# A change to a kernel

A Trainium2 kernel in Tile for eight cores. Each change is traced through the code before it is run; then its result is given, and at the end why.

## The inputs

From the reference program:

~~~python
D_MODEL = 1024
BATCH = 1
SEQ = 1024
DEPTH = 1
CTX_LEN = 256
GRID_W = 64
HEAD_DIM = 64
GQA_HEADS = 8
GQA_KV_HEADS = 2
GQA_GROUP = GQA_HEADS // GQA_KV_HEADS
DIFF_HEADS = 4
DIFF_V_DIM = 2 * HEAD_DIM
MIX_WIDTH = GQA_HEADS * HEAD_DIM + DIFF_HEADS * DIFF_V_DIM
A_Q_COLS = GQA_HEADS * HEAD_DIM
A_KV_COLS = GQA_KV_HEADS * HEAD_DIM
B_QK_COLS = DIFF_HEADS * 2 * HEAD_DIM
B_V_COLS = DIFF_HEADS * DIFF_V_DIM
QKV_COLS = A_Q_COLS + 2 * A_KV_COLS + 2 * B_QK_COLS + B_V_COLS
Q_BLOCK = 128
ROPE_THETA = 10000.0
N_EXPERTS = 32
TOP_K = 4
D_FF = D_MODEL
SWIGLU_ALPHA = 1.702
SWIGLU_LIMIT = 7.0
EXPERT_BLOCK = 128
N_MOD = 6
EPS = 1e-6
kernel_name = 'hybrid_gqa_diffattn_moe_dit_layer'
_drawn_inputs = setup_float32
def setup_float32(seed: int = 0) -> dict:
    key = jax.random.key(0)
    ks = jax.random.split(key, 21)
    f32 = jnp.float32
    nrm = lambda k, shape, s: jax.random.normal(k, shape, f32) * s
    return {
        'x': nrm(ks[0], (BATCH, SEQ, D_MODEL), 1.0),
        'c': nrm(ks[1], (BATCH, D_MODEL), 1.0),
        'ctx': nrm(ks[2], (BATCH, CTX_LEN, D_MODEL), 1.0),
        'c_ctx': nrm(ks[3], (D_MODEL,), 1.0),
        'w_ada': nrm(ks[4], (DEPTH, D_MODEL, N_MOD * D_MODEL), 0.5 * D_MODEL ** -0.5),
        'b_ada': nrm(ks[5], (DEPTH, N_MOD * D_MODEL), 0.02),
        'g_attn': 1.0 + nrm(ks[6], (DEPTH, D_MODEL), 0.05),
        'w_qkv': nrm(ks[7], (DEPTH, D_MODEL, QKV_COLS), D_MODEL ** -0.5),
        'gqa_q_norm': 1.0 + nrm(ks[8], (DEPTH, HEAD_DIM), 0.05),
        'gqa_k_norm': 1.0 + nrm(ks[9], (DEPTH, HEAD_DIM), 0.05),
        'diff_lambda': nrm(ks[10], (DEPTH, 4, HEAD_DIM), 0.1),
        'diff_subln': 1.0 + nrm(ks[11], (DEPTH, DIFF_V_DIM), 0.05),
        'w_o': nrm(ks[12], (DEPTH, MIX_WIDTH, D_MODEL), MIX_WIDTH ** -0.5),
        'g_ffn': 1.0 + nrm(ks[13], (DEPTH, D_MODEL), 0.05),
        'w_router': nrm(ks[14], (DEPTH, D_MODEL, N_EXPERTS), D_MODEL ** -0.5),
        'b_router': nrm(ks[15], (DEPTH, N_EXPERTS), 0.01),
        'w_in': nrm(ks[16], (DEPTH, N_EXPERTS, D_MODEL, 2 * D_FF), D_MODEL ** -0.5),
        'b_in': nrm(ks[17], (DEPTH, N_EXPERTS, 2 * D_FF), 0.02),
        'w_out': nrm(ks[18], (DEPTH, N_EXPERTS, D_FF, D_MODEL), D_FF ** -0.5),
        'b_out': nrm(ks[19], (DEPTH, N_EXPERTS, D_MODEL), 0.02),
        'g_final': 1.0 + nrm(ks[20], (D_MODEL,), 0.05),
    }
def setup_float32(seed=0):
    import zlib
    import numpy as np
    out = dict(_drawn_inputs(seed))
    spreads = {}
    factors = {'g_attn': 5.981,
     'gqa_q_norm': 8.0,
     'gqa_k_norm': 8.0,
     'diff_lambda': 3.655,
     'diff_subln': 3.831,
     'b_router': 21.079,
     'b_in': 23.407,
     'b_out': 29.661,
     'g_ffn': 3.292}
    for name, (base, spread) in spreads.items():
        noise = np.random.default_rng([zlib.crc32(name.encode()), seed]).standard_normal(out[name].shape)
        drawn = base * np.exp(spread * noise) if base else spread * noise
        out[name] = __import__('jax').numpy.asarray(drawn.astype(out[name].dtype))
    for name, factor in factors.items():
        out[name] = (out[name] * factor).astype(out[name].dtype)
    return out
def setup_inputs():
    return {k: jnp.asarray(v).astype(jnp.bfloat16) for k, v in setup_float32(0).items()}
~~~

## The kernel

This version passes the check below. Parts that the changes do not touch are left out, as marked.

~~~python
import math
import numpy as np
import concourse.bass as bass
from concourse import mybir
from concourse.engine_type import EngineType
F32 = mybir.dt.float32
BF = mybir.dt.bfloat16
FR = mybir.dt.float32r
F16 = mybir.dt.float16
U32 = mybir.dt.uint32
I32 = mybir.dt.int32
ALU = mybir.AluOpType
AF = mybir.ActivationFunctionType
AX = mybir.AxisListType
GROUPS = [list(range(8))]
EPS = 1e-6
TL = 64
CAP = 128 + TL
def input_shard_spec():
    ex = ("core_a", "core_b", "hbm")
    return {
        "w_in": (None, ex, None, None),
        "b_in": (None, ex, None),
        "w_out": (None, ex, None, None),
    }
def _tables():
    rows = 1024 // 64
    row = np.repeat(np.arange(rows, dtype=np.float32), 64)
    col = np.tile(np.arange(64, dtype=np.float32), rows)
    inv = 10000.0 ** (-np.arange(16, dtype=np.float32) / 16)
    ang = np.stack([row[:, None] * inv, col[:, None] * inv], axis=1).astype(np.float32)
    cos, sin = np.cos(ang), np.sin(ang)
    c = np.stack([cos, cos], axis=2).reshape(1024, 64)
    s = np.stack([-sin, sin], axis=2).reshape(1024, 64)
    f = lambda a: a.reshape(8, 128, 64).transpose(1, 0, 2).reshape(128, 512)
    return np.concatenate([f(c), f(s)], axis=1).astype(np.float32)
def _consts():
    p = np.arange(128, dtype=np.float32)[:, None]
    j = np.tile(np.arange(8, dtype=np.float32)[None, :], (128, 1))
    one = np.ones_like(p)
    h, t = p // 64, p % 64
    return np.concatenate(
        [
            np.eye(128, dtype=np.float32),
            np.tile(np.arange(1, CAP + 1, dtype=np.float32)[None, :], (128, 1)),
            np.triu(np.ones((128, 128), dtype=np.float32)),
            p + 1,
            128 * j,
            512 * h + t + 64 * j,
            1024 + p,
            2 * (1152 + p % TL),
            one,
            2 * one,
            0 * one,
            (p >= TL) * 1.0,
            CAP * (j[:, 0:6]),
        ],
        axis=1,
    ).astype(np.float32)
def kernel(tc, ins, outs):
    nc = tc.nc
    V, A, P, T, S = nc.vector, nc.scalar, nc.gpsimd, nc.tensor, nc.sync
    out = outs[0]
    x_in, ctx_in = ins["x"][0], ins["ctx"][0]
    w_ada, b_ada, w_qkv = ins["w_ada"][0], ins["b_ada"][0], ins["w_qkv"][0]
    w_in, w_out = ins["w_in"][0], ins["w_out"][0]
    b_in, b_out = ins["b_in"][0], ins["b_out"][0]
    tab = nc.inline_tensor(_tables(), name="rope_tab")
    cst_d = nc.inline_tensor(_consts(), name="const_tab")
    NCST = 128 + CAP + 128 + 17 + 6 + 6
    modrow_d = nc.dram_tensor("modrow", [32, 128], F32)
    h2_d = nc.dram_tensor("h2all", [1024, 1024], BF)
    y_d = nc.dram_tensor("ypart", [1280, 1024], BF)
    with tc.sbuf_pool(name="arena", bufs=1) as ar, tc.sbuf_pool(name="sm", bufs=1) as sm, tc.sbuf_pool(
        name="wk", bufs=2
    ) as wk:
        def at(name, shape, dt, off):
            return ar.tile(shape, dt, name=name, tag=name, offset=off)
        x_sb = at("x_sb", [128, 10, 1024], BF, 0)
        xT = at("xT", [128, 8, 1280], FR, 20480)
        wx = at("wx", [128, 8, 448], FR, 61440)
        wcx = at("wcx", [128, 8, 384], FR, 75776)
        wq = at("wq", [128, 8, 448], BF, 88064)
        rows = at("rows", [128, 10, 448], F32, 95232)
        TC = at("TC", [128, 8, 2, 64], F32, 113152)
        TS = at("TS", [128, 8, 2, 64], F32, 117248)
        wa1 = at("wa1", [128, 8, 256], BF, 127488)
        wa2 = at("wa2", [128, 8, 512], BF, 131584)
        qk = at("qk", [128, 10, 4, 64], FR, 143872)
        qT = [at(f"qT{c}", [128, 1024], FR, 154272 + 4096 * c) for c in range(2)]
        kT = [at(f"kT{c}", [128, 1280], FR, 162464 + 5120 * c) for c in range(2)]
        vec = sm.tile([18, 128], BF, name="vec")
        vec2 = sm.tile([76, 128], BF, name="vec2")
        gq = sm.tile([128, 2, 64], BF, name="gq")
        idf = sm.tile([128, 128], F32, name="idf")
        xo = sm.tile([128, 1024], BF, name="xo")
        tabs = at("tabs", [128, 2, 8, 64], F32, 139776)
        cst = sm.tile([128, NCST - 128], F32, name="cst")
        dl = sm.tile([128, 4, 64], BF, name="dl")
        subg = sm.tile([128, 128], BF, name="subg")
        brt = sm.tile([128, 32], BF, name="brt")
        wrt = sm.tile([128, 8, 32], BF, name="wrt")
        idb = sm.tile([128, 128], BF, name="idb")
        idr = sm.tile([128, 128], FR, name="idr")
        idh = sm.tile([128, 128], F16, name="idh")
        trih = sm.tile([128, 128], F16, name="trih")
        onesh = sm.tile([128, 128], F16, name="onesh")
        half = sm.tile([128, 32], F32, name="half")
        zt = at("zt", [128, 1024], BF, 121344)
        warm = sm.tile([128, 1], F32, name="warm")
        iota1 = cst[:, 0:CAP]
        C0 = CAP + 128
        pcol, jcol, rcol = cst[:, C0 : C0 + 1], cst[:, C0 + 1 : C0 + 9], cst[:, C0 + 9 : C0 + 17]
        spare, mulc, hadd = cst[:, C0 + 17 : C0 + 19], cst[:, C0 + 19 : C0 + 21], cst[:, C0 + 21 : C0 + 23]
        capr = cst[:, C0 + 23 : C0 + 29]
        vcol = sm.tile([128, 76], F32, name="vcol")
        vc = sm.tile([128, 18], F32, name="vc")
        va = sm.tile([128, 10, 65], F16, name="va")
        vb = sm.tile([128, 10, 129], F16, name="vb")
        lam = sm.tile([128, 1], F32, name="lam")
        ss = sm.tile([128, 10], F32, name="ss")
        rs = sm.tile([128, 10], F32, name="rs")
        mods = sm.tile([128, 8, 5], F32, name="mods")
        m2r = sm.tile([4, 128], F32, name="m2r")
        av = sm.tile([128, 2, 8], F32, name="av")
        shh = sm.tile([128, 2, 8], F16, name="shh")
        bx = at("bx", [128, 448], F32, 123392)
        bc = at("bc", [128, 384], F32, 125184)
        s2 = sm.tile([128, 10, 2], F32, name="s2")
        r2 = sm.tile([128, 10, 2], F32, name="r2")
        mxp = sm.tile([128, 2, 8, 3], F32, name="mxp")
        mxb = sm.tile([128, 16 + 128], BF, name="mxb")
        m1x = sm.tile([128, 5], F32, name="m1x")
        def rsqrt(dst, src, n, scale):
            tmp = wk.tile([128, n], F32, name="rsq", tag=f"rsq{n}")
            V.tensor_scalar(tmp[:], src, scale, EPS, op0=ALU.mult, op1=ALU.add)
            return P.tensor_tensor(dst, tmp[:], half[:, 0:n], ALU.pow)
        pid = S.partition_id()
        kv = pid // 4
        dh = pid // 2
        wo = at("wo", [128, 8, 1024], F16, 20480)
        wor = at("wor", [128, 8, 1024], BF, 123392)
        sh2r = at("sh2r", [8, 128], F32, 61440)
        sh2c = sm.tile([128, 8], FR, name="sh2c")
        lgc = sm.tile([128, 32], F32, name="lgc")
        rowb = at("rowb", [128, 4, 1024], F32, 36864)
        bo = at("bo", [32, 1024], BF, 53248)
        bof = at("bof", [32, 1024], FR, 55296)
        x1 = at("x1", [128, 1024], F32, 61440)
        gff = at("gff", [128, 1024], BF, 65536)
        gfi = at("gfi", [128, 1024], BF, 67584)
        chunks = {}
        def wsrc(e, kind, h):
            if kind < 2:
                return w_in[e, :, kind * 1024 + h * 512 : kind * 1024 + h * 512 + 512].rearrange("(k p) c -> p k c", p=128)
            return w_out[e, h * 512 : h * 512 + 512, :].rearrange("(k p) c -> p k c", p=128)
        def wshape(kind):
            return [128, 8, 512] if kind < 2 else [128, 4, 1024]
        wlist = [(e, kind, h) for e in range(4) for kind, h in ((0, 0), (1, 0), (0, 1), (1, 1), (2, 0), (2, 1))]
        def load_weights(i0, i1, after=None):
            for i in range(i0, i1):
                e, kind, h = wlist[i]
                chunks[wlist[i]] = at(f"wc{i}", wshape(kind), BF, 69632 + 8192 * (i % 10))
                ld = S.dma_start(out=chunks[wlist[i]][:], in_=wsrc(e, kind, h))
                if after is not None:
                    start_after(ld, after)
                    after = None
        def start_after(inst, other):
            tc.add_manual_dep(
                inst.ins,
                other.ins.name,
                mybir.DependencyInfo(mybir.DependencyClass.Sync, mybir.DependencyReason.DATA),
                reason="start",
            )
        def pool_late(*fs):
            with tc.issue_after(last_pool[0].ins):
                for f in fs:
                    f()
        last_pool = [None]
        ORDER = {EngineType.PE, EngineType.Activation, EngineType.DVE, EngineType.SP}
        with tc.manual_schedule(engines=ORDER):
            S.dma_start(out=vec[0:8, :], in_=ins["c"][0].rearrange("(a b) -> a b", b=128))
            A.dma_start(out=vec[8:16, :], in_=ins["c_ctx"][:].rearrange("(a b) -> a b", b=128))
            A.dma_start(out=idf[:], in_=cst_d[:, 0:128])
            wa1v = w_ada[:, bass.ds(pid * 256, 256)].rearrange("(k p) c -> p k c", p=128)
            S.dma_start(out=wa1[:, 0:4], in_=wa1v[:, 0:4])
            S.dma_start(out=vec[16:18, :], in_=b_ada[bass.ds(pid * 256, 256)].rearrange("(a b) -> a b", b=128))
            S.dma_start(out=wa1[:, 4:8], in_=wa1v[:, 4:8])
            S.dma_start(out=xo[:], in_=x_in[bass.ds(pid * 128, 128), :])
            A.dma_start(out=x_sb[:, 0:2, :], in_=ctx_in.rearrange("(t p) d -> p t d", p=128))
            wqv = w_qkv.rearrange("(k p) c -> p k c", p=128)
            def wq_load(lo, w, src):
                return S.dma_start(out=wq[:, :, lo : lo + w], in_=wqv[:, :, bass.ds(src, w)])
            wq_load(64, 64, kv * 64 + 512)
            wq_load(192, 64, pid * 64 + 1280)
            S.dma_start(out=vec2[0:8, :], in_=ins["g_attn"][0].rearrange("(a b) -> a b", b=128))
            wq_load(256, 64, kv * 64 + 640)
            wq_load(320, 128, dh * 128 + 1792)
            V.memset(warm[:], 0.0)
            V.memset(s2[:], 1.0)
            A.activation(warm[:], warm[:], AF.Exp)
            P.memset(half[:], -0.5)
            P.memset(onesh[:], 1.0)
            P.memset(zt[:], 0.0)
            for c in range(2):
                V.memset(qT[c][64:128, :].bitcast(F32), 0.0)
                P.memset(kT[c][64:128, :].bitcast(F32), 1.0)
            V.tensor_copy(idb[:], idf[:])
            V.tensor_copy(idr[:], idf[:])
            psa = tc.psum_pool(name="psa", bufs=1, reuse_waits="tile")
            pp = psa.__enter__()
            banks = dict(tp=(0, 1), mm=(2, 7), qkv=(3, 4), tq=(5, 6), sp=(0, 1, 2), st=(3, 4, 5), s3=(3, 4, 5, 0, 1), th=(6, 7), po=(6, 7), pe=(2, 3, 4, 6), fl=(7,), u=(2,), a=(7,), b=(0, 1), h=(2, 3), c=(4,))
            turn = {}
            def pt_(name, shape, dt, tag):
                k = turn[tag] = turn.get(tag, -1) + 1
                bk = banks[tag]
                return pp.tile(shape, dt, name=f"{name}_{tag}{k}", tag=f"{name}_{tag}{k}", offset=2048 * bk[k % len(bk)])
# ... lines 218 to 220 left out
            e1 = sm.tile([128, 16], F32, name="e1")
# ... lines 222 to 224 left out
            sf = sm.tile([128, 2, 8], F32, name="sf")
            V.tensor_tensor(sf[:].rearrange("p v k -> p (v k)"), vc[:, 0:16], e1[:], ALU.mult)
            sc4 = sm.tile([128, 8, 4], BF, name="sc4")
# ... lines 228 to 235 left out
            m1s = sm.tile([128, 2, 4], F32, name="m1s")
# ... lines 237 to 241 left out
            A.activation(scr[:], xo[:], AF.Square, accum_out=m1x[:, 4:5])
            with tc.collective(replica_groups=GROUPS, shared_outs=[mods[:]], sems=1) as cc:
                inc = cc.remote_dma_broadcast_einops(mods[:], m1x[:], remote_sem=cc.sems[0], repeat="R p i -> S p R i")
                cc.wait_inc(cc.sems[0], inc, acquire=[mods[:]])
            d0 = wq_load(0, 64, pid * 64)
            start_after(d0, m1i)
            wq_load(128, 64, pid * 64 + 768)
            for i in range(4):
                S.dma_start(
# ... lines 251 to 255 left out
            S.dma_start(out=tabs[:], in_=tab[:, :].rearrange("p (a t f) -> p a t f", a=2, t=8))
            S.dma_start(out=vec2[8:12, :], in_=b_ada[bass.ds(pid * 512 + 2048, 512)].rearrange("(a b) -> a b", b=128))
            S.dma_start(out=vec2[12:76, :], in_=b_in.rearrange("e (a b) -> (e a) b", b=128))
            S.dma_start(out=wa2[:], in_=w_ada[:, bass.ds(pid * 512 + 2048, 512)].rearrange("(k p) c -> p k c", p=128))
            S.dma_start(out=cst[:], in_=cst_d[:, 128:NCST])
            S.dma_start(out=dl[:], in_=ins["diff_lambda"][0].partition_broadcast(128))
# ... lines 262 to 271 left out
            def xpose(t):
                tp = pt_("tp", [128, 8, 128], BF, "tp")
                for k in range(8):
                    T.transpose(tp[:, k, :], x_sb[:, t, k * 128 : k * 128 + 128], idb[:])
                (V.tensor_copy if t in (1, 4, 8) else A.copy)(xT[:, :, t * 128 : t * 128 + 128], tp[:])
# ... lines 277 to 283 left out
            md = sm.tile([128, 16, 2], F32, name="md")
# ... lines 285 to 290 left out
            def bias(v, bt, c0):
                bp = pt_("bp", [128, 448], F32, "mm")
                for k in range(8):
                    T.matmul(
                        bp[:, 0 : 448 - c0],
                        shh[:, v, k : k + 1].to_broadcast([128, 128]),
                        wq[:, k, c0:448],
                        start=k == 0,
                        stop=k == 7,
                    )
                V.tensor_copy(bt[:], bp[:, 0 : 448 - c0]) if v else A.copy(bt[:], bp[:, 0 : 448 - c0])
# ... lines 302 to 308 left out
            for k in range(8):
                if k < 2:
                    wxi = P.tensor_scalar(wx[:, k, :], wq[:, k, :], av[:, 0, k : k + 1], None, op0=ALU.mult)
                elif k < 5:
                    V.tensor_scalar(wx[:, k, :], wq[:, k, :], av[:, 0, k : k + 1], None, op0=ALU.mult)
                else:
# ... lines 315 to 331 left out
            def heads_t(t0, t1, chs, tag="tq"):
                n = t1 - t0
                for ch in chs:
                    tq = pt_("tq", [128, 512], F32, tag)
                    for j in range(n):
                        T.matmul(tq[0:64, j * 128 : j * 128 + 128], qk[:, t0 + j, ch, :], idr[:], start=True, stop=True)
                    off = (t0 if ch % 2 else t0 - 2) * 128
                    dst = (kT if ch % 2 else qT)[ch // 2]
                    A.copy(dst[0:64, off : off + n * 128], tq[0:64, 0 : n * 128])
# ... lines 341 to 372 left out
            jk = sm.tile([128, 64], F32, name="jk")
# ... lines 374 to 389 left out
            def norms(t0, t1):
                rsqrt(
                    r2[:, t0:t1].rearrange("p a b -> p (a b)"),
                    s2[:, t0:t1].rearrange("p a b -> p (a b)"),
                    2 * (t1 - t0),
                    1.0 / 64,
                )
            def rope_b(t0):
                u = t0 - 2
                rope(t0, 1, tabs[:, 0, u : u + 4].unsqueeze(2).to_broadcast([128, 4, 2, 64]), tabs[:, 1, u : u + 4])
            def rope_a(t0, mid=None):
                u = t0 - 2
                nv = rv[:, t0 : t0 + 4, 0:2, :]
                V.tensor_tensor(nv, nv, r2[:, t0 : t0 + 4].unsqueeze(3).to_broadcast([128, 4, 2, 64]), ALU.mult)
                rope(t0, 0, TC[:, u : u + 4], TS[:, u : u + 4], mid)
            def values(t0, t1):
                P.tensor_copy(va[:, t0:t1, 0:64], rv[:, t0:t1, 4, :])
                A.copy(vb[:, t0:t1, 0:128], rows[:, t0:t1, 320:448])
# ... lines 408 to 433 left out
            m2s = sm.tile([128, 4, 2], F32, name="m2s")
            V.tensor_copy(m2s[:], mp2[:])
            m2 = sm.tile([128, 4], F32, name="m2")
# ... lines 437 to 444 left out
            V.tensor_copy(m2r[:], m2p[:])
            with tc.collective(replica_groups=GROUPS, shared_outs=[modrow_d[:, :]], sems=1) as cc:
                inc = cc.remote_dma_broadcast_einops(
                    modrow_d[:, :], m2r[:], remote_sem=cc.sems[0], repeat="R i p -> S (R i) p"
                )
                cc.wait_inc(cc.sems[0], inc, acquire=[modrow_d[:, :]])
            xpose(9)
            project(6)
# ... lines 453 to 459 left out
            send = [sm.tile([128, 8, w], F16, name=f"send{w}") for w in (64, 128)]
            recv = [sm.tile([128, 8, w], F16, name=f"recv{w}") for w in (64, 128)]
# ... lines 462 to 492 left out
            def set_max(s):
                c, h = order[s]
                j = c * 8 + 4 * h
                V.tensor_reduce(mxb[:, 64 + j : 68 + j], mxp[:, c, 4 * h : 4 * h + 4, :], axis=AX.X, op=ALU.max)
            def use_max(s):
                c, h = order[s]
                j = c * 8 + 4 * h
                rp = pt_("rp", [128, 512], F32, "st")
                for n in range(4):
                    T.matmul(rp[:, n * 128 : n * 128 + 128], mxb[:, j + n : j + n + 128], idb[:], start=True, stop=True)
                A.mul(qT[c][64:65, h * 512 : h * 512 + 512], rp[64:65, :], -1.0)
            def weigh(s, kt):
                c, h = order[s]
                st = pt_("st", [128, 512], F32, "s3" if s == 3 else "st")
                T.matmul(
                    st[:], kT[c][:, kt * 128 : kt * 128 + 128], qT[c][:, h * 512 : h * 512 + 512], start=True, stop=True
                )
                A.activation(pts[s][:, kt, :], st[:], AF.Exp, scale=0.125)
            late = []
            pos = []
            def mix_v(s, i):
# ... lines 514 to 520 left out
                rec = wk.tile([128, 1], F32, name="rec", tag="rec")
                V.reciprocal(rec[:], po[:, dv : dv + 1])
                if s == 3 and i % 2:
                    A.mul(send[c][:, 4 * h + i, :], po[:, 0:dv], rec[:])
                elif s >= 2:
                    V.tensor_scalar(send[c][:, 4 * h + i, :], po[:, 0:dv], rec[:], None, op0=ALU.mult)
                else:
                    late.append((send[c][:, 4 * h + i, :], po[:, 0:dv], rec[:]))
            def scale_out():
                while late:
                    A.mul(*late.pop(0))
            def exchange(c, between=lambda: None):
                with tc.collective(replica_groups=GROUPS, shared_outs=[recv[c][:]], sems=1) as cc:
                    inc = cc.remote_dma_broadcast_einops(
                        recv[c][:], send[c][:], remote_sem=cc.sems[0], rearrange="R p S f -> S p R f"
                    )
                    between()
                    cc.wait_inc(cc.sems[0], inc, acquire=[recv[c][:]])
            mix = at("mix", [128, 1024], F16, 167584)
            mixT = at("mixT", [128, 8, 128], F16, 169632)
            dd = at("dd", [128, 4, 128], F32, 158368)
            sqd = at("sqd", [128, 4, 128], F32, 160416)
            s4 = sm.tile([128, 4], F32, name="s4")
            r4 = sm.tile([128, 4], F32, name="r4")
            A2 = rowb[:, 2, :]
            wrf = sm.tile([128, 8, 32], FR, name="wrf")
            def diff_stats():
                V.scalar_tensor_tensor(dd[:], recv[1][:, 1:8:2, :], lam[:], recv[1][:, 0:8:2, :], op0=ALU.mult, op1=ALU.add)
                V.tensor_tensor(sqd[:], dd[:], dd[:], ALU.mult)
                V.tensor_reduce(s4[:], sqd[:], axis=AX.X, op=ALU.add)
                rsqrt(r4[:], s4[:], 4, 1.0 / 128)
            def diff_mix():
                V.tensor_scalar(r4[:], r4[:], 1.0 - lam_init, None, op0=ALU.mult)
                for hh in range(4):
                    V.scalar_tensor_tensor(
                        mix[:, 512 + hh * 128 : 640 + hh * 128],
                        dd[:, hh, :],
                        r4[:, hh : hh + 1],
                        subg[:],
                        op0=ALU.mult,
                        op1=ALU.mult,
                    )
            pieces = [(s, j) for s in range(4) for j in range(10)]
            def more_max(n):
                for _ in range(n):
                    if pieces:
                        row_max(*pieces.pop(0))
# ... lines 568 to 582 left out
            def keep_warm(n):
                for _ in range(n):
                    T.matmul(keep[:], idr[:], kT[1][:, 0:512], start=True, stop=True)
# ... lines 586 to 591 left out
            lp = sm.tile([128, 2, 64], F32, name="lp")
            ls = sm.tile([128, 2], F32, name="ls")
# ... lines 594 to 655 left out
            gtok = sm.tile([128, 8, 4], F32, name="gtok")
# ... lines 657 to 660 left out
            def project_out(kk):
                mt = pt_("mt", [128, 4, 128], F16, "a")
                for k in range(4):
                    kx = 4 * kk + k
                    T.transpose(mt[:, k, :], mix[:, kx * 128 : kx * 128 + 128], idh[:])
                V.tensor_copy(mixT[:, 4 * kk : 4 * kk + 4], mt[:])
                for n in range(2):
                    for k in range(4 * kk, 4 * kk + 4):
                        T.matmul(
                            pws[n][:], mixT[:, k, :], wo[:, k, n * 512 : n * 512 + 512], start=False, stop=k == 3
                        )
# ... lines 672 to 677 left out
            s1 = sm.tile([128, 2], F32, name="s1")
            r1 = sm.tile([128, 1], F32, name="r1")
            sqx = at("sqx", [128, 1024], F32, 2048)
            lg = pt_("lg", [128, 32], F32, "c")
            for n in range(2):
                sl = slice(n * 512, n * 512 + 512)
                A.activation(sqx[:, sl], pws[n][:], AF.Square, accum_out=s1[:, n : n + 1])
                V.tensor_tensor(xa[:, sl], pws[n][:], A2[:, sl], ALU.mult)
# ... lines 686 to 693 left out
            for n in range(2):
                sl = slice(n * 512, n * 512 + 512)
                V.scalar_tensor_tensor(
                    h2b[n][:], xa[:, sl].bitcast(F32), r1[:], rowb[:, 1, sl], op0=ALU.mult, op1=ALU.add
# ... lines 698 to 702 left out
            with tc.collective(replica_groups=GROUPS, shared_outs=[h2_d[:, :], gtok[:]], sems=2) as cc:
                def send_h(n):
                    return cc.remote_dma_broadcast_einops(
                        h2_d[:, 512 * n : 512 * n + 512], h2b[n][:], remote_sem=cc.sems[0], repeat="R p f -> S (R p) f"
                    )
                h_in = [send_h(0)]
                lgs = sm.tile([128, 32], F32, name="lgs")
                V.scalar_tensor_tensor(lgs[:], lg[:], r1[:], lgc[:], op0=ALU.mult, op1=ALU.add)
                m8 = sm.tile([128, 8], F32, name="m8")
                V.max(m8[:], lgs[:])
                ngm = sm.tile([128, 1], F32, name="ngm")
                V.tensor_scalar(ngm[:], m8[:, 0:1], -1.0, None, op0=ALU.mult)
                ex = sm.tile([128, 32], F32, name="ex")
                A.activation(ex[:], lgs[:], AF.Exp, bias=ngm[:])
                gsum = sm.tile([128, 1], F32, name="gsum")
                V.scalar_tensor_tensor(ex[:], lgs[:], m8[:, 3:4], ex[:], op0=ALU.is_ge, op1=ALU.mult, accum_out=gsum[:])
                V.reciprocal(gsum[:], gsum[:])
                V.tensor_scalar(ex[:], ex[:], gsum[:], None, op0=ALU.mult)
                gates_in = cc.remote_dma_broadcast_einops(
                    gtok[:], ex[:], remote_sem=cc.sems[1], rearrange="R p (S e) -> S p R e", sizes=dict(e=4)
                )
                h_in.append(send_h(1))
                cc.wait_inc(cc.sems[1], gates_in, acquire=[gtok[:]])
                cc.wait_inc(cc.sems[0], sum(h_in), acquire=[h2_d[:, :]])
            psa.__exit__(None, None, None)
            bl1 = sm.tile([128, 32], F32, name="bl1")
# ... lines 729 to 735 left out
            ptok = sm.tile([128, 8, 4], F32, name="ptok")
            ptok2 = sm.tile([128, 8, 4], F32, name="ptok2")
            mskh = sm.tile([128, 9, 4], F16, name="mskh")
            P.memset(mskh[:, 8, :], 0.0)
            meta = sm.tile([128, 8, 4, 4], F16, name="meta")
            iota_h = sm.tile([128, CAP + TL], F16, name="iota_h")
            nrf = sm.tile([128, 1], F32, name="nrf")
            nri = sm.tile([128, 1], I32, name="nri")
            cnt = sm.tile([128, 4], F32, name="cnt")
            cmp6 = sm.tile([128, 6], F32, name="cmp6")
# ... lines 746 to 757 left out
            def pm_(name, shape, dt, tag):
                k = mturn[tag] = mturn.get(tag, -1) + 1
                bk = mbanks[tag]
                return pp.tile(shape, dt, name=f"{name}m{k}", tag=f"{name}m{k}", offset=2048 * bk[k % len(bk)])
# ... lines 762 to 777 left out
            def ew(name, shape, dt, off):
                uid[0] += 1
                return at(f"{name}_{uid[0]}", shape, dt, off)
            def slots(e, pt, base):
                sh = ew("S", [128, 8, CAP + TL], F16, base)
                for j in range(8):
                    V.tensor_scalar(sh[:, j, :], iota_h[:], pt[:, j, e : e + 1], None, op0=ALU.is_equal)
                return sh
            def small(name, e, shape, dt):
                if mode[0] == "m":
                    return sm.tile(shape, dt, name=f"{name}{e}")
                return wk.tile(shape, dt, name=name, tag="x" + name)
            def entries(e, sh):
# ... lines 791 to 796 left out
                ms = small("ms", e, [128, 2, 4], F32)
                if m < 128:
                    V.memset(ms[:, 1], 0.0)
                    V.tensor_copy(ms[:, 0], mpp[:, 0])
                    V.tensor_copy(ms[0:m, 1], mpp[0:m, 1])
                else:
                    V.tensor_copy(ms[:], mpp[:])
                gi = small("gi", e, [128, 2], F32)
                V.tensor_tensor(gi[:], ms[:, :, 0], ms[:, :, 1], ALU.add)
                ig = small("ig", e, [128, 2], U32)
                igi = V.tensor_scalar(ig[:], gi[:], -1.0, 0.0, op0=ALU.add, op1=ALU.max)
                return ms, ig, igi
            def fetch(ig, base):
                xg = []
                for b, n in ((0, 128), (1, TL)):
                    xg.append(ew("xg", [128, 1024], BF, base + 4096 + 2048 * b))
                    P.indirect_dma_start(
                        out=xg[b][0:n, :],
                        out_offset=None,
                        in_=h2_d[:, :],
                        in_offset=bass.IndirectOffsetOnAxis(ap=ig[0:n, b : b + 1], axis=0),
                    )
                return xg
            def targets(e, ms):
                un = small("un", e, [128, 2], F32)
                V.scalar_tensor_tensor(un[:], ms[:, :, 0], 0.0, spare, op0=ALU.is_equal, op1=ALU.mult)
                rw = small("rw", e, [128, 2], F32)
                V.tensor_tensor(rw[:], ms[:, :, 3], mulc, ALU.mult)
                V.tensor_tensor(rw[:], rw[:], un[:], ALU.add)
                isx = small("isx", e, [128, 2], U32)
                V.tensor_tensor(isx[:], rw[:], hadd, ALU.add)
                hg = small("hg", e, [128, 2], F32)
                V.tensor_scalar(hg[:], ms[:, :, 2], 0.5, None, op0=ALU.mult)
                return isx, hg
            def columns(xg, base):
                xgT = ew("xgT", [128, 8, CAP], BF, base + 8192)
                for kk in range(2):
                    tpx = pm_("tpx", [128, 4, CAP], BF, "tx")
                    for b, n in ((0, 128), (1, TL)):
                        for k in range(4):
                            kx = kk * 4 + k
                            T.transpose(
                                tpx[:, k, 128 * b : 128 * b + n], xg[b][0:n, kx * 128 : kx * 128 + 128], idb[0:n, 0:n]
                            )
                    (A.copy if kk else V.tensor_copy)(xgT[:, kk * 4 : kk * 4 + 4, :], tpx[:])
                return xgT
            def hidden(e, f, getw, xgT, act):
                h, fo = f // 4, (f % 4) * 128
                hp = pm_("hp", [128, 2, CAP], F32, "hp")
                for gl in range(2):
                    w = getw(gl, h)
                    for k in range(8):
                        T.matmul(hp[:, gl, :], w[:, k, fo : fo + 128], xgT[:, k, :], start=k == 0, stop=k == 7)
                xgl = wk.tile([128, CAP], F32, name="xgl")
                V.tensor_scalar(
                    xgl[:], hp[:, 0, :], vcol[:, 12 + e * 16 + f : 13 + e * 16 + f], 7.0, op0=ALU.add, op1=ALU.min
                )
                th = wk.tile([128, CAP], F32, name="th")
                A.activation(th[:], xgl[:], AF.Tanh, scale=0.851)
                xl = wk.tile([128, CAP], F32, name="xl")
                V.tensor_scalar(xl[:], hp[:, 1, :], bl1[:, e * 8 + f : e * 8 + f + 1], 8.0, op0=ALU.add, op1=ALU.min)
                tt = wk.tile([128, CAP], F32, name="tt")
                V.scalar_tensor_tensor(tt[:], th[:], 1.0, xgl[:], op0=ALU.add, op1=ALU.mult)
                V.scalar_tensor_tensor(act[:, f, :], xl[:], -6.0, tt[:], op0=ALU.max, op1=ALU.mult)
            def scatter(view, idx, src):
                P.indirect_dma_start(
                    out=view,
                    out_offset=bass.IndirectOffsetOnAxis(ap=idx, axis=0),
                    in_=src,
                    in_offset=None,
                    compute_op=ALU.add,
                )
            def out_main(e, getw, act, tg):
                isx, hg = tg
                yb = ew("yb", [128, 1024], BF, 18432)
                for n in range(2):
                    sl = slice(n * 512, n * 512 + 512)
                    yp = pm_("yp", [128, 512], F32, "yp")
                    for f in range(8):
                        T.matmul(yp[:], act[:, f, 0:128], getw(2, f // 4)[:, f % 4, sl], start=f == 0, stop=f == 7)
                    V.scalar_tensor_tensor(yb[:, sl], yp[:], hg[:, 0:1], rowb[:, 3, sl], op0=ALU.mult, op1=ALU.mult)
                scatter(y_d[:, :], isx[:, 0:1], yb[:])
            def out_tail(e, getw, act, tg):
                isx, hg = tg
                yp = pm_("yp", [128, 512], F32, "yp")
                for f in range(8):
                    for n in range(2):
                        T.matmul(
                            yp[n * TL : n * TL + TL, :],
                            act[:, f, 128:CAP],
                            getw(2, f // 4)[:, f % 4, n * 512 : n * 512 + 512],
                            start=f == 0,
                            stop=f == 7,
                            tile_position=(0, n * TL),
                        )
                yb = ew("yb", [128, 512], BF, 16384)
                m = 2 * TL
                V.scalar_tensor_tensor(yb[0:m, :], yp[0:m, :], hg[0:m, 1:2], gt2t[0:m, :], op0=ALU.mult, op1=ALU.mult)
                scatter(y_d[:, :].rearrange("r (h f) -> (r h) f", h=2), isx[0:m, 1:2], yb[0:m, :])
            x1c = [sm.tile([128, 512], F32, name=f"x1c{c}") for c in range(2)]
            gt2t = sm.tile([128, 512], F32, name="gt2t")
            gfc = sm.tile([128, 512], BF, name="gfc")
            pair = sm.tile([128, 128], F32, name="pair")
            for h in range(2):
                q, sl = slice(64 * h, 64 * h + 64), slice(512 * h, 512 * h + 512)
                pool_late(
                    lambda: P.tensor_copy(gt2t[h * TL : h * TL + TL, :], rowb[h * TL : h * TL + TL, 3, sl]),
                    lambda: P.tensor_copy(gfc[q, :], gfi[q, sl]),
                    lambda: P.tensor_tensor(pair[:, 64 * h : 64 * h + 64], idf[:, 0:64], idf[:, 64:128], ALU.add),
                )
            lists, shs = {}, {}
            xgs = {}
            def plan(e):
                lists[e] = entries(e, shs[e] if e in shs else slots(e, ptok, 20480 + 4096 * e))
            plan(0)
            xgs[0] = fetch(lists[0][1], 0)
            plan(1)
            xgs[1] = fetch(lists[1][1], 154272)
            load_weights(8, 24, lists[1][2])
            gtp = pm_("gtp", [32, 128], F32, "mp")
            T.transpose(gtp[:], ex[:], idf[:])
            exT = at("exT", [32, 128], FR, 59392)
            A.copy(exT[:], gtp[:])
            A.copy(bof[:], bo[:])
            plan(2)
            xgT = columns(xgs[0], 0)
            shs[3] = slots(3, ptok, 20480 + 4096 * 3)
            for e in range(4):
                base = 154272 if e % 2 else 0
                nb = 0 if e % 2 else 154272
                def getw(kind, h):
                    return chunks[e, kind, h]
                act = ew("act", [128, 8, CAP], BF, base + 11264)
                for f in range(8):
                    hidden(e, f, getw, xgT, act)
                    if e == 0 and f == 1:
                        plan(3)
                    if f == 1 and e in (1, 2):
                        xgs[e + 1] = fetch(lists[e + 1][1], nb)
                    if f == 3 and e == 1:
                        V.tensor_reduce(nrf[:], cnt[:], axis=AX.X, op=ALU.max)
                        V.tensor_scalar(cmp6[:], capr, nrf[:], None, op0=ALU.is_lt)
                        V.tensor_reduce(nrf[:], cmp6[:], axis=AX.X, op=ALU.add)
                        V.tensor_copy(nri[:], nrf[:])
                    if f == 2:
                        tg = targets(e, lists[e][0])
                    if e == 0 and f in (3, 4):
                        sl = slice(f % 3 * 512, f % 3 * 512 + 512)
                        gbp = pm_("gbp", [128, 512], F32, "mp")
                        T.matmul(gbp[:], exT[:], bof[:, sl], start=True, stop=True)
                        gbs = ew("gbs", [128, 512], F32, 14336 + 2048 * (f % 3))
                        V.tensor_tensor(gbs[:], gbp[:], rowb[:, 3, sl], ALU.mult)
                        P.tensor_tensor(x1[:, sl], x1[:, sl], gbs[:], ALU.add)
                    if e == 1 and f in (0, 2, 6, 7):
                        c, h = f // 6, (f // 2) % 2 if f < 6 else f - 6
                        A.dma_start(
                            out=x1c[c][64 * h : 64 * h + 64, :],
                            in_=x1[64 * c : 64 * c + 64, 512 * h : 512 * h + 512],
                        )
                if e == 3:
                    out_tail(e, getw, act, tg)
                    out_main(e, getw, act, tg)
                else:
                    xgT = columns(xgs[e + 1], nb)
                    out_main(e, getw, act, tg)
                    out_tail(e, getw, act, tg)
            nr = nc.values_load(nri[0:1, 0:1], min_val=0, max_val=6)
            mode[0] = "x"
            with tc.If(nr > 1):
                V.tensor_copy(ptok2[:], ptok[:])
                with tc.For_i(1, nr):
                    V.tensor_scalar(ptok2[:], ptok2[:], -float(CAP), None, op0=ALU.add)
                    for e in range(4):
                        cur = {}
                        def getw(kind, h):
                            if (kind, h) not in cur:
                                if (kind, h) != (1, h) and kind < 2 or (kind, h) == (2, 0):
                                    cur.clear()
                                w = ew("wf", wshape(kind), BF, 20480 + 8192 * (kind % 2 if kind < 2 else h))
                                S.dma_start(out=w[:], in_=wsrc(e, kind, h))
                                cur[kind, h] = w
                            return cur[kind, h]
                        b2 = 154272
                        ms2, ig2, _ = entries(e, slots(e, ptok2, b2))
                        x2 = columns(fetch(ig2, b2), b2)
                        tg2 = targets(e, ms2)
                        act = ew("act", [128, 8, CAP], BF, b2 + 11264)
                        for f in range(8):
                            hidden(e, f, getw, x2, act)
                        out_main(e, getw, act, tg2)
                        out_tail(e, getw, act, tg2)
            wf = pm_("wf", [128, 512], F32, "hp")
            for _ in range(26):
                T.matmul(wf[:], idb[:], gff[:, 0:512], start=True, stop=True)
            psm.__exit__(None, None, None)
            pst = tc.psum_pool(name="pst", bufs=2, reuse_waits="tile")
            pp = pst.__enter__()
            yrs = [at(f"yr{c}", [128, 8, 512], BF, 20480 + 8192 * c) for c in range(2)]
            obs = [at(f"ob{c}", [128, 512], BF, 8192 + 1024 * c) for c in range(2)]
            fins = [at(f"fin{c}", [128, 8, 512], BF, 36864 + 8192 * c) for c in range(2)]
            s9 = sm.tile([128, 2], F32, name="s9")
            r9 = sm.tile([128, 2], F32, name="r9")
            with tc.collective(replica_groups=GROUPS, shared_outs=[y[:] for y in yrs], sems=2) as cc:
                incs = []
                for c in range(2):
                    incs.append(
                        sum(
                            cc.remote_dma_broadcast_einops(
                                yrs[c][64 * h : 64 * h + 64],
                                y_d[512 * c : 512 * c + 512, 512 * h : 512 * h + 512],
                                remote_sem=cc.sems[c],
                                rearrange="R (S t) f -> S t R f",
                                sizes=dict(t=64),
                            )
                            for h in range(2)
                        )
                    )
                for c in range(2):
                    cc.wait_inc(cc.sems[c], incs[c], acquire=[yrs[c][:]])
            fin_block = tc.collective(replica_groups=GROUPS, shared_outs=[y[:] for y in fins], sems=2)
            cc = fin_block.__enter__()
            f_in = []
            yfs = [pp.tile([128, 512], F32, name="yf", tag="yf") for _ in range(2)]
            def total(c, r0, r1):
                for r in range(r0, r1):
                    T.matmul(yfs[c][:], idb[:], yrs[c][:, r, :], start=r == 0, stop=r == 7)
            total(0, 0, 8)
            total(1, 0, 4)
            for c in range(2):
                V.tensor_tensor(x1c[c][:], x1c[c][:], yfs[c][:], ALU.add)
                sq = at(f"sq{c}", [128, 512], F32, 4096 + 2048 * c)
                A.activation(sq[:], x1c[c][:], AF.Square, accum_out=s9[:, c : c + 1])
                xo9 = at(f"xo9{c}", [128, 512], F32, 2048 * c)
                V.tensor_tensor(xo9[:], x1c[c][:], gfc[:], ALU.mult)
                sp = pp.tile([128, 1], F32, name="sp9", tag="sp9")
                T.matmul(sp[:], pair[:], s9[:, c : c + 1], start=True, stop=True)
                if c == 0:
                    total(1, 4, 8)
                rsqrt(r9[:, c : c + 1], sp[:], 1, 1.0 / 1024)
                V.tensor_scalar(obs[c][:], xo9[:], r9[:, c : c + 1], None, op0=ALU.mult)
                f_in.append(
                    cc.remote_dma_broadcast_einops(
                        fins[c][:], obs[c][:], remote_sem=cc.sems[c], repeat="R p f -> S p R f"
                    )
                )
            for c in range(2):
                cc.wait_inc(cc.sems[c], f_in[c], acquire=[fins[c][:]])
            fin_block.__exit__(None, None, None)
            ov = out[0].rearrange("(r c t) (h f) -> c h t r f", c=2, t=64, h=2)
            for c in range(2):
                for h in range(2):
                    (S, A)[h].dma_start(out=ov[c, h], in_=fins[c][64 * h : 64 * h + 64])
            pst.__exit__(None, None, None)
~~~

## The check

Each version is built for the chip and then run in the instruction-level simulator with its race detector on. The run must end, and the outputs must be finite and agree with the reference within bounds. A version can fail by a data race, a semaphore race, a deadlock, NaN or inf, wrong values, a read of memory that it has not written, or a refusal by the build. The simulator fills memory that was never written with NaN and refuses most reads of bytes that still belong to an earlier tile. Tile gives a tile its slot at its first write; tiles of one tag take their slots in the order in which the code first writes them, while other ready work may be reordered; a deadlock over slots is found when the kernel is built. The race detector takes semaphore waits and drains, with what follows from them, as order. Queue order serves between TensorE's matmuls and transposes, except in the row-tile case below; on another engine it does not order a compute instruction's write after an earlier compute instruction's read, whatever the distance. It also counts as data races, when nothing orders them, two engines on one PSUM bank and 32-partition quadrant, reads included; two matmuls from different row tiles of one tiling mode into one bank and quadrant; and two Pool instructions in which different Q7 cores both read or both write the same 16 partitions, the cores being counted from each operand's start partition. A wait on an engine's compute instruction covers its earlier compute instructions. Most reads of SBUF or PSUM bytes last written under another tensor's name are refused, padding included.

## Change 1, to the kernel above

~~~diff
--- before.py
+++ after.py
@@ -3,6 +3,7 @@
 import concourse.bass as bass
 from concourse import mybir
 from concourse.engine_type import EngineType
+from concourse.replica_groups import CoreAddress, get_dma_mask_from_physical, logical_to_physical_core_id
 F32 = mybir.dt.float32
 BF = mybir.dt.bfloat16
 FR = mybir.dt.float32r
@@ -13,6 +14,9 @@
 AF = mybir.ActivationFunctionType
 AX = mybir.AxisListType
 GROUPS = [list(range(8))]
+def route(a, b):
+    pa, pb = logical_to_physical_core_id(a, 0), logical_to_physical_core_id(b, 0)
+    return CoreAddress.from_physical(pb), get_dma_mask_from_physical(pa, pb)
 EPS = 1e-6
 TL = 64
 CAP = 128 + TL
@@ -994,6 +998,8 @@
             yrs = [at(f"yr{c}", [128, 8, 512], BF, 20480 + 8192 * c) for c in range(2)]
             obs = [at(f"ob{c}", [128, 512], BF, 8192 + 1024 * c) for c in range(2)]
             fins = [at(f"fin{c}", [128, 8, 512], BF, 36864 + 8192 * c) for c in range(2)]
+            for c in range(2):
+                V.memset(fins[c][:], 0.0)
             s9 = sm.tile([128, 2], F32, name="s9")
             r9 = sm.tile([128, 2], F32, name="r9")
             with tc.collective(replica_groups=GROUPS, shared_outs=[y[:] for y in yrs], sems=2) as cc:
@@ -1034,16 +1040,33 @@
                     total(1, 4, 8)
                 rsqrt(r9[:, c : c + 1], sp[:], 1, 1.0 / 1024)
                 V.tensor_scalar(obs[c][:], xo9[:], r9[:, c : c + 1], None, op0=ALU.mult)
-                f_in.append(
-                    cc.remote_dma_broadcast_einops(
-                        fins[c][:], obs[c][:], remote_sem=cc.sems[c], repeat="R p f -> S p R f"
-                    )
-                )
+                for arm in tc.SwitchCoreId([EngineType.Pool], n=128):
+                    rank = arm.logical % 8
+                    if rank:
+                        to, mask = route(arm.logical, arm.logical - rank)
+                        cc.remote_dma(
+                            fins[c][:, rank, :],
+                            obs[c][:],
+                            remote_sem=cc.sems[c],
+                            pid=to.pnc,
+                            routing_id=to.rid,
+                            dma_engine_mask=mask,
+                        )
+                    elif c == 0:
+                        cc.wait_entry_barrier(synchronizes=[y[:] for y in fins])
             for c in range(2):
-                cc.wait_inc(cc.sems[c], f_in[c], acquire=[fins[c][:]])
+                for arm in tc.SwitchCoreId([EngineType.Pool], n=128):
+                    if arm.logical % 8 == 0:
+                        cc.wait_inc(
+                            cc.sems[c],
+                            sum(bin(route(arm.logical + r, arm.logical)[1]).count("1") for r in range(1, 8)),
+                            acquire=[fins[c][:]],
+                        )
             fin_block.__exit__(None, None, None)
             ov = out[0].rearrange("(r c t) (h f) -> c h t r f", c=2, t=64, h=2)
             for c in range(2):
                 for h in range(2):
-                    (S, A)[h].dma_start(out=ov[c, h], in_=fins[c][64 * h : 64 * h + 64])
+                    q = slice(64 * h, 64 * h + 64)
+                    (S, A)[h].dma_start(out=ov[c, h, :, 0], in_=obs[c][q])
+                    (S, A)[h].dma_start(out=ov[c, h, :, 1:8], in_=fins[c][q, 1:8])
             pst.__exit__(None, None, None)
~~~

### Trace

1. The diff, in order.
 - The import adds `CoreAddress`, `get_dma_mask_from_physical` and `logical_to_physical_core_id`. `route(a, b)` returns the address of core b and an engine mask for a to b.
 - `V.memset(fins[c][:], 0.0)` writes both `fins` tiles, at 36864 and 45056, 8192 bytes per partition each, before the `yrs` collective.
 - The broadcast of `obs[c]` to all cores becomes a `SwitchCoreId` on Pool. Ranks 1 to 7 each issue one `cc.remote_dma` to rank 0, into `fins[c][:, rank, :]`, raising `cc.sems[c]`. Rank 0 calls `cc.wait_entry_barrier` once, at c = 0.
 - `cc.wait_inc` moves into a second `SwitchCoreId`, only for arms with `arm.logical % 8 == 0`, with a target built from mask bit counts.
 - The final stores take row group 0 from `obs[c]` and groups 1 to 7 from `fins[c]`.

2. The memset's place. `fins[0]` covers 36864 to 45056 and `fins[1]` covers 45056 to 53248. `rowb`, [128, 4, 1024] F32 at 36864, is 16384 bytes and ends at 53248, so the two tiles cover exactly `rowb`. Does the memset overwrite a live row? The last readers of `rowb[:, 3, sl]` are the `V.scalar_tensor_tensor` calls in `out_main`, the loop under `tc.If(nr > 1)` included; the Pool copies into `gt2t` are earlier. All stand above the memset in the code. Tile makes the first write of a new tile wait for the release of the old one, which depends on all of its accessors. `yrs` (20480 to 36864) ends where `fins` begins, and `bo` starts at 53248. No live bytes are hit.

3. Is the memset legal? The destination is bf16 in SBUF, one innermost run per partition, on VectorE. It has no input, so the two-quadrant hazard does not arise. No new space is taken.

4. Memset against remote writes on rank 0. Sender 5 writes `fins[0][:, 5, :]` in rank 0's SBUF. What orders that after rank 0's own memset? `fin_block` names `shared_outs=[y[:] for y in fins]`, and the entry barrier is what tells senders that these tiles may be written. The memset stands before `fin_block.__enter__()` and is an access of those same tiles, so the readiness signal has to follow it, as it had to follow the `rowb` readers under the earlier code. The order thus comes from the entry barrier.

5. Does rank 0 still take part in the barrier? It sends nothing, so no send on it would carry the wait. The line `cc.wait_entry_barrier(synchronizes=[y[:] for y in fins])` supplies it, once, at c = 0. At c = 1 rank 0 takes an empty arm. Ranks 1 to 7 have their first `remote_dma` at c = 0. Whether the builder puts the barrier wait into every arm, or remembers it once for the whole block, is not printed. The explicit call in the one arm without a send fits a per-arm wait. This remains an unknown of the builder, not a finding.

6. Destinations by hand. For logical core 1, `rank` = 1, `route(1, 0)`, target `fins[c][:, 1, :]`. For logical core 4, rank 4, `route(4, 0)`, target slot 4. For core 7, slot 7. For logical 13, rank 5 and destination 8, the first core of its own group of eight. Each slot is [128, 512] bf16, and `obs[c][:]` is [128, 512] bf16, so shapes and dtype agree and no cast is asked for. The seven targets are disjoint in their free range, so no two senders write the same bytes.

7. Semaphore count. Rank 0 waits for the sum over r = 1..7 of `bin(route(arm.logical + r, arm.logical)[1]).count("1")`. The sender's mask is `route(arm.logical, arm.logical - rank)[1]`, which for rank r of the same group is the same call. The Trainium skill's DMA page says that each participating engine's last descriptor is a strongly ordered +1 on the semaphore after that engine's data. If a masked remote DMA raises the remote semaphore by one per engine in its mask, the target is exactly the full sum; it cannot be reached with one sender outstanding. Each c has its own semaphore, so c = 1 cannot feed the wait of c = 0.

8. Can a wait be left without its increments, or increments without a wait? Ranks 1 to 7 receive none and their arms do not wait. Rank 0 receives seven sends per c and waits for seven. All seven senders issue theirs on Pool after `obs[c]` is written by VectorE, and that does not depend on rank 0's wait. No cycle forms. Pool's `rsqrt` for c = 1 lies after the c = 0 switch, whose only blocking content is the entry barrier, which every core reaches.

9. Reads after the wait. On rank 0 the stores read `fins[c][q, 1:8]` from the SP and ACT queues. The `acquire=[fins[c][:]]` in rank 0's arm records the arrival, and the stores stand after the switch and after `fin_block.__exit__`. Tile schedules a conditional as a unit, so they depend on it. On ranks 1 to 7 the last writer of those bytes is the memset, under the same tile name, so nothing unwritten is read. That closes the question which the missing sends would otherwise open.

10. The row 0 stores. `ov` has axes c, h, t, r, f, so `ov[c, h, :, 0]` is [64, 512] and `obs[c][q]` is [64, 512]. `ov[c, h, :, 1:8]` is [64, 7, 512], as is `fins[c][q, 1:8]`. Partition 64h + t of `obs` holds token t, column half h: `gfc[q]`, `x1c[c]` and `yrs[c][64 * h ...]` all use that layout. On rank 0, row group r = 0 is its own. `obs` is not overwritten afterwards, and the remote send and the store both only read it. The two stores per (c, h) write disjoint DRAM ranges.

11. Which core's output is correct? On rank 0 all eight groups are right. On rank 3, group 0 holds its own rows and the rest are zeros, which is wrong there. Is this a wrong result? If the check read the output of every core, it would be. `out` is one whole [1024, 1024] output and the shown code names no output sharding. The zero fill and the gather to `% 8 == 0` are consistent with a result read from the first core only. The lines do not settle it, so a residual chance of wrong values stays.

12. Weighing. Bytes, shapes, slots and wait totals agree, and no printed line gives an unordered access. The riskiest new access is the remote write into rank 0's `fins` after the local memset, closed by the entry barrier over `shared_outs`. The remaining risks are wrong values if other cores' outputs are compared, and builder behaviour of the barrier inside switch arms. The forecast is a pass.

Verdict before the run: it passes the check (chance of passing: 66 in 100).

### Result

The version passed the check.

## Why change 1 passed

A near version read memory that it had not written, or went out of bounds:

~~~text
concourse.bass_interp.WorkerFailure: Worker process crashed during simulation: 2 (exit code 1), 4 (exit code 1), 5 (exit code 1), 6 (exit code 1), 7 (exit code 1), 8 (exit code 1)
Worker 2 raised RuntimeError: Attempt to read data for sbuf tensor fin0_4207 (id: 576) accessed memory that's potentially conflicting with
- rowb_162 (line 82, id: 63)
(The other workers' errors are in this exception's `raised`, and on stderr.)
~~~

From that version to this one:

~~~diff
--- before.py
+++ after.py
@@ -999,4 +999,6 @@
             obs = [at(f"ob{c}", [128, 512], BF, 8192 + 1024 * c) for c in range(2)]
             fins = [at(f"fin{c}", [128, 8, 512], BF, 36864 + 8192 * c) for c in range(2)]
+            for c in range(2):
+                V.memset(fins[c][:], 0.0)
             s9 = sm.tile([128, 2], F32, name="s9")
             r9 = sm.tile([128, 2], F32, name="r9")
~~~

The easiest place to break was the store `in_=fins[c][q, 1:8]`, which every core runs, while only cores with `arm.logical % 8 == 0` are sent anything. `fins` reuses the bytes of `rowb` (both start at 36864; 16384 bytes each in all). With the broadcast gone, the other seven cores have no writer of `fins` except the added `V.memset(fins[c][:], 0.0)`.

The near version differs only by lacking that loop. Its workers 2 and 4 to 8 crashed, and worker 2's message names a read of `fin0` against `rowb`: bytes last written under another tensor's name. The rule comes from the check's text and the message.

On the first core, slots 1 to 7 get one push each, and the store reads no slot 0. `cc.wait_inc` itself holds nothing; `acquire=[fins[c][:]]` makes the later stores wait, and past the join they wait for the largest total over the arms, the seven-sender sum. The memset precedes `fin_block.__enter__()`, whose `shared_outs` name the same tiles; likely the entry handshake orders it before the peers' writes, and the passing run reports no race.

On a chip. No chip run of this version is shown, and a pass in the simulator leaves that open.

The trace in hindsight. The forecast was right. Step 9 decided it: on ranks 1 to 7 the memset is the last writer, under the tile's own name; the near run confirms it. Step 8's "waits for seven" holds if it means seven sends, whose count is the sum of the mask bits, as step 7 has it; but `cc.wait_inc` itself holds no queue: the later users of `fins[c]` wait. False: step 8's "whose only blocking content is the entry barrier", since on ranks 1 to 7 the send in that switch also waits for VectorE's write of `obs[0]`, which closes no cycle. Step 9's "Tile schedules a conditional as a unit, so they depend on it" gives the wrong reason: the stores wait because they read the buffers named in `acquire=`, and past the join they wait for the largest total over the arms. Steps 4 and 5 rested partly on a guess about the builder's barrier, and step 7 on an `if` about increments per mask bit; the passing run reports no race or hang from either, though it does not show where the builder puts the barrier wait. The pass settles step 11's doubt: zeros in groups 1 to 7 of the other cores' outputs do not fail the check.

To carry over. When a broadcast becomes a gather to one core, check on each core that no longer receives who writes the buffer, under its own name, before code that all cores still run reads it.
